# A change to a kernel

A Trainium2 kernel in Tile. Each change is traced through the code before it is run; then its result is given, and at the end why.

## The inputs

From the reference program:

~~~python
D_MODEL = 1024
BATCH = 1
SEQ = 2048
DEPTH = 1
G_GROUPS = 8
G_WIDTH = 512
G_HEAD = G_WIDTH // G_GROUPS
CHUNK = 128
R_WIDTH = 512
R_HEAD = 64
R_HEADS = R_WIDTH // R_HEAD
DECAY_LORA = 32
AAA_LORA = 32
GATE_LORA = 96
D_FF = 4 * D_MODEL
ALPHA = (2.0 * DEPTH) ** 0.25
BETA = (8.0 * DEPTH) ** -0.25
LN_EPS = 1e-5
GN_EPS = 64e-5
R_SHIFT_COLS = 3 * R_WIDTH + DECAY_LORA + AAA_LORA + GATE_LORA
IN_COLS = 2 * G_WIDTH + R_SHIFT_COLS + 2 * D_MODEL
kernel_name = 'hybrid_gmlp_rwkv7_deepnorm_adaln'
_first_inputs = setup_inputs
~~~

## The kernel

This version passes the check below. Parts that the changes do not touch are left out, as marked.

~~~python
from contextlib import ExitStack
import concourse.bass as bass
import concourse.tile as tile
from concourse import mybir
from concourse.masks import make_identity
F32 = mybir.dt.float32
F32R = mybir.dt.float32r
AF = mybir.ActivationFunctionType
ALU = mybir.AluOpType
AX = mybir.AxisListType
PSUM = bass.MemoryType.PSUM
DRAM = bass.MemoryType.DRAM
P = 128
D = 1024
S = 2048
KT = D // P
TB = 512
NB = S // TB
HB = 256
C = 64
NC = HB // C
GW = 512
RW = 512
NP = 4
DFF = 4096
LN_EPS = 1e-5
GN_EPS = 64e-5
ALPHA = 2.0 ** 0.25
KAPPA = 0.6065306597126334
VCOLS = {}
# ... lines 31 to 40 left out
NV = _n
class Body:
    def __init__(self, tc, A, out, dbg=None, nblocks=NB):
        self.tc, self.nc, self.A, self.out = tc, tc.nc, A, out
        self.dbg = dbg or {}
        self.nblocks = nblocks
        with ExitStack() as ctx:
            self.ctx = ctx
            self.main()
    def pool(self, ctx, name, bufs=1, **kw):
        return ctx.enter_context(self.tc.tile_pool(name=name, bufs=bufs, **kw))
    def dump(self, key, ap):
        if key in self.dbg:
            self.nc.sync.dma_start(out=self.dbg[key], in_=ap)
    def main(self):
        nc, ctx = self.nc, self.ctx
        self.const = self.pool(ctx, "const")
        self.wp = self.pool(ctx, "wp")
        self.work = self.pool(ctx, "work")
        self.hp = self.pool(ctx, "hp")
        self.ps = self.pool(ctx, "ps", space=PSUM)
        self.dr = self.pool(ctx, "dr", bufs=2, space=DRAM)
        with ExitStack() as cs:
            self.sp = self.pool(cs, "setup", side="right", reuse_waits="tile")
            self.setup()
        for b in range(self.nblocks):
            self.block(b)
    def vec(self, name, i=0, w=1):
        o, _ = VCOLS[name]
        return self.vecs[:, o + i:o + i + w]
    def setup(self):
        nc, A, const = self.nc, self.A, self.const
        self.vecs = const.tile([P, NV], F32, name="vecs")
        nc.sync.dma_start(out=self.vecs, in_=A["vecs"])
        self.ident = const.tile([P, P], F32, name="ident")
        make_identity(nc, self.ident)
        strict_incl = const.tile([P, 2, C], F32, name="mask_e")
        incl_strict = const.tile([P, 2, C], F32, name="mask_o")
# ... lines 79 to 87 left out
        self.scanmask = const.tile([P, HB], F32, name="scanmask")
        nc.vector.memset(self.scanmask, 1.0)
        nc.vector.memset(self.scanmask.rearrange("p (c t) -> p c t", t=C)[:, :, 0:1], 0.0)
        self.neghalf = const.tile([P, 32], F32, name="neghalf")
        nc.gpsimd.memset(self.neghalf, -0.5)
        self.unit0 = const.tile([P, 16, 32], F32, name="unit0")
        nc.gpsimd.memset(self.unit0, 1.0)
        for q in (0, 1):
            r = slice(q * C, q * C + C)
            nc.gpsimd.affine_select(
                out=self.unit0[r], in_=self.unit0[r], pattern=[[1, 16], [-1, 32]], base=16 * q,
                channel_multiplier=0, compare_op=ALU.is_equal, fill=0.0)
        self.lora = const.tile([C, 2, RW], F32, name="lora")
        nc.sync.dma_start(out=self.lora, in_=A["lora"])
        self.gup = const.tile([96, RW], F32, name="gup")
        nc.sync.dma_start(out=self.gup, in_=A["w_gate_up"])
        self.ind = const.tile([P, NP, 8], F32, name="ind")
# ... lines 105 to 108 left out
        self.rkmat = const.tile([P, NP, P], F32, name="rkmat")
# ... lines 110 to 115 left out
        self.hv = const.tile([P, 16 + 4 * 6], F32, name="hv")
# ... lines 117 to 126 left out
        self.wsT = const.tile([P, 8, P], F32, name="wsT")
# ... lines 128 to 130 left out
        ones = self.work.tile([P, C], F32, name="ones", tag="t2", bufs=3)
        nc.vector.memset(ones, 1.0)
        self.spB = const.tile([P, 4, P], F32, name="spB")
        rs = self.ps.tile([P, 4, P], F32, name="rs", tag="mm", bufs=4)
# ... lines 135 to 142 left out
        self.bvB = const.tile([P, GW], F32, name="bvB")
        nc.sync.dma_start(out=self.bvB, in_=A["b_v"].partition_broadcast(P))
        self.carry = const.tile([P, 14], F32, name="carry")
        nc.vector.memset(self.carry, 0.0)
        self.Sc = [const.tile([P, NP, C], F32, name=f"Sc{i}") for i in range(2)]
        nc.vector.memset(self.Sc[0], 0.0)
        self.scur = 0
        sc = const.tile([P, KT], F32, name="silu")
# ... lines 151 to 154 left out
        sdram = self.dr.tile([KT, P], F32, name="sdram", tag="sdram", bufs=1)
        nc.sync.dma_start(out=sdram.rearrange("k p -> p k"), in_=sc, allow_slow_non_contiguous=True)
        self.siluB = self.sp.tile([P, D], F32, name="siluB")
        nc.sync.dma_start(out=self.siluB, in_=sdram.rearrange("k p -> (k p)").partition_broadcast(P))
        self.mod = const.tile([P, 48], F32, name="mod")
        self.mods(range(0, 16))
        self.mods(range(16, 48))
        self.sc1p = const.tile([P, 8], F32, name="sc1p")
        nc.vector.tensor_scalar(self.sc1p, self.mod[:, 8:16], 1.0, None, op0=ALU.add)
        self.dump("mod", self.mod)
        sc2p = const.tile([P, 8], F32, name="sc2p")
        nc.vector.tensor_scalar(sc2p, self.mod[:, 32:40], 1.0, None, op0=ALU.add)
        f = const.tile([P, 4, 8], F32, name="lnf")
# ... lines 168 to 174 left out
        g = const.tile([P, 2, 8], F32, name="gvec")
        nc.vector.tensor_scalar(g[:, 0], self.mod[:, 16:24], 0.5, None, op0=ALU.mult)
        nc.vector.tensor_mul(g[:, 1], self.mod[:, 16:24], self.vec("b_out", 0, 8))
        self.gdram = self.dr.tile([2, KT, P], F32, name="gdram", tag="gdram", bufs=1)
        nc.sync.dma_start(out=self.gdram.rearrange("a k p -> p a k"), in_=g, allow_slow_non_contiguous=True)
    def mods(self, tiles):
        nc = self.nc
        for n in tiles:
            w = self.wp.tile([P, D], F32, name="wada", tag="raw", bufs=3)
            nc.sync.dma_start(out=w, in_=self.A["w_ada"][n])
            junk = self.sp.tile([P, D], F32, name="junk", tag="junk", bufs=1)
            nc.vector.scalar_tensor_tensor(junk, w, 1.0, self.siluB, op0=ALU.mult, op1=ALU.mult,
                                           accum_out=self.mod[:, n:n + 1])
            nc.vector.tensor_add(self.mod[:, n:n + 1], self.mod[:, n:n + 1], self.vec("b_ada", n))
    def split(self, src, hi, lo, eng=None):
        nc = self.nc
        if eng == "v":
            nc.vector.tensor_copy(out=hi, in_=src)
        else:
            nc.scalar.copy(out=hi, in_=src)
        nc.vector.tensor_sub(lo, src, hi.bitcast(F32))
    def weights(self, src, n=D):
        raw = self.wp.tile([P, D], F32, name="wraw", tag="raw", bufs=3)
        self.nc.sync.dma_start(out=raw[:, :n], in_=src)
        hi = self.wp.tile([P, D], F32R, name="whi", tag="whi", bufs=2)
        lo = self.wp.tile([P, D], F32R, name="wlo", tag="wlo", bufs=2)
        self.split(raw[:, :n], hi[:, :n], lo[:, :n])
        return hi, lo
    def mm3(self, ps, wh, wl, xh, xl, start, stop):
        nc = self.nc
        nc.tensor.matmul(ps, lhsT=wh, rhs=xh, start=start, stop=False)
        nc.tensor.matmul(ps, lhsT=wh, rhs=xl, start=False, stop=False)
        nc.tensor.matmul(ps, lhsT=wl, rhs=xh, start=False, stop=stop)
    def fm(self, src, xs, m=P, kt=KT, koff=0):
        hi, lo = self.weights(src, kt * m)
        ps = self.ps.tile([P, TB], F32, name="fm_ps", tag="mm", bufs=4)
        for k in range(kt):
            self.mm3(ps[:m], hi[:, k * m:(k + 1) * m], lo[:, k * m:(k + 1) * m],
                     xs[0][:, koff + k], xs[1][:, koff + k], k == 0, k == kt - 1)
        return ps[:m]
    def rsqrt(self, out, var, eps, scale=1.0):
        nc = self.nc
        nc.vector.tensor_scalar(out, var, scale, eps, op0=ALU.mult, op1=ALU.add)
        nc.gpsimd.tensor_tensor(out=out, in0=out, in1=self.neghalf[:out.shape[0], :out.shape[1]], op=ALU.pow)
    def block(self, b):
        self.hT = self.load_h(b)
        with ExitStack() as c1:
            self.zp = self.pool(c1, f"z{b}", reuse_waits="tile")
            z = self.proj_rwkv(b)
            self.ya = self.zp.tile([P, 4, TB], F32, name="ya")
            with ExitStack() as c2:
                self.rp = self.pool(c2, f"r{b}", reuse_waits="tile")
                self.interleave([self.rwkv(b, z), self.side(b)])
            cr = ExitStack()
            self.lnp = self.pool(cr, f"ln{b}", reuse_waits="tile", side="right")
            with ExitStack() as c3:
                self.bp = self.pool(c3, f"b{b}", reuse_waits="tile")
                z1 = self.merge_out(b, z)
        with ExitStack() as c4:
            self.fp = self.pool(c4, f"f{b}", reuse_waits="tile")
            h2, res = self.second_input(z1)
            cr.close()
            self.fp = self.pool(c4, f"g{b}", reuse_waits="tile")
            self.ff(b, h2, res)
    def interleave(self, gens):
        live = list(gens)
        while live:
            for g in list(live):
                try:
                    next(g)
                except StopIteration:
                    live.remove(g)
    def load_h(self, b):
        nc = self.nc
        hi = self.hp.tile([P, KT, TB], F32R, name="h_hi", tag="hi")
        lo = self.hp.tile([P, KT, TB], F32R, name="h_lo", tag="lo")
        for j in range(4):
            raw = self.wp.tile([P, 2, TB], F32, name="xraw", tag="raw", bufs=3)
            nc.sync.dma_start(out=raw, in_=self.A["xT"][b, j])
            for kk in range(2):
                k = 2 * j + kk
                t = self.work.tile([P, TB], F32, name="ht", tag="t2", bufs=3)
                nc.scalar.activation(t, raw[:, kk], AF.Identity, scale=self.sc1p[:, k:k + 1], bias=self.mod[:, k:k + 1])
                self.split(t, hi[:, k], lo[:, k], "v")
        return hi, lo
    def shift_mix(self, ps, m, bias, mu, i, out):
        nc = self.nc
        zr = self.work.tile([P, TB + 1], F32, name="zraw", tag="zraw", bufs=2)[:m]
        nc.gpsimd.tensor_copy(out=zr[:, 0:1], in_=self.carry[:m, i:i + 1])
        nc.scalar.activation(zr[:, 1:], ps, AF.Identity, bias=bias)
        nc.gpsimd.tensor_copy(out=self.carry[:m, i:i + 1], in_=zr[:, TB:TB + 1])
        d = self.work.tile([P, TB], F32, name="zd", tag="t2", bufs=3)[:m]
        nc.vector.tensor_sub(d, zr[:, 0:TB], zr[:, 1:])
        nc.vector.scalar_tensor_tensor(out, d, mu, zr[:, 1:], op0=ALU.mult, op1=ALU.add)
    def proj_rwkv(self, b):
        nc, A, zp = self.nc, self.A, self.zp
        z = {}
        xwa = zp.tile([C, TB], F32, name="xwa")
        self.shift_mix(self.fm(A["w_xwa"], self.hT, m=C), C, self.vec("b_xwa")[:C], self.vec("mu_xwa")[:C], 12, xwa)
        nc.scalar.activation(xwa[0:32], xwa[0:32], AF.Tanh)
        xg = zp.tile([96, TB], F32, name="xg")
        self.shift_mix(self.fm(A["w_xg"], self.hT, m=96), 96, self.vec("b_xg")[:96], self.vec("mu_xg")[:96], 13, xg)
        nc.scalar.activation(xg, xg, AF.Tanh, scale=0.5)
        nc.vector.tensor_scalar(xg, xg, 0.5, 0.5, op0=ALU.mult, op1=ALU.add)
        z["xwa"], z["xg"] = xwa, xg
        for p in range(NP):
            for j, kind in enumerate("rkv"):
                i = 4 * j + p
                t = zp.tile([P, TB], F32, name=f"z{kind}{p}")
                self.shift_mix(self.fm(A["w_rkv"][i], self.hT), P, self.vec("b_rkv", i), self.vec("mu_rkv", i), i, t)
                z[kind, p] = t
        if b == 0:
            self.dump("zr0", z["r", 0])
            self.dump("zk3", z["k", 3])
        return z
    def rwkv(self, b, z):
        for h in range(TB // HB):
            yield from self.rwkv_half(b, h, z)
    def rwkv_half(self, b, h, z):
        nc, rp, ps = self.nc, self.rp, self.ps
        work = rp
        ts = slice(h * HB, h * HB + HB)
        E, O = slice(0, C), slice(C, P)
        half = (E, O)
        ch = lambda ap: ap.rearrange("p (c t) -> p c t", t=C)
        G = [rp.tile([P, NP, NC, P], F32, name=f"G{i}", tag=f"G{i}") for i in range(2)]
        AB = rp.tile([P, NP, NC, P], F32, name="AB", tag="AB")
        BK = rp.tile([P, NP, NC, P], F32, name="BK", tag="BK")
        PC = rp.tile([P, NC, NP], F32, name="PC", tag="PC")
        ksqs = []
        pst = lambda shape, name: ps.tile(shape, F32, name=name, tag="rw", bufs=2)
        ca, cr = (0, C), (C, 0)
        for p in range(NP):
            fs = slice(p * P, p * P + P)
            zr, zk, zv = (z[kind, p][:, ts] for kind in "rkv")
            w1 = lambda name, bufs=1: work.tile([P, HB], F32, name=name, tag=name, bufs=bufs)
            ua = pst([P, 2, HB], "ua")
            nc.tensor.matmul(ua[:, 0], lhsT=self.lora[:, 0, fs], rhs=z["xwa"][:, ts], start=True, stop=True)
            nc.tensor.matmul(ua[:, 1], lhsT=self.lora[:, 1, fs], rhs=z["xwa"][:, ts], start=True, stop=True)
# ... lines 314 to 320 left out
            pt = work.tile([P, NC, C + 1], F32, name="pt", tag="pt", bufs=2)
# ... lines 322 to 330 left out
            bk = work.tile([P, NC, P], F32, name="bk", tag="bk", bufs=2)
# ... lines 332 to 340 left out
            ksq = work.tile([P, HB], F32, name="ksq", tag="ksq", bufs=4)
# ... lines 342 to 364 left out
        ssq = work.tile([8, HB], F32, name="ssq", tag="ssq", bufs=1)
        nc.vector.tensor_scalar(ssq, ssp, 1e-24, None, op0=ALU.max)
        sqd = self.dr.tile([8, NC, C], F32, name="sqd", tag="sqd")
        nc.gpsimd.dma_start(out=sqd, in_=ch(ssq))
        abd = self.dr.tile([2, NP * NC, C, C], F32, name="abd", tag="abd")
# ... lines 370 to 372 left out
        L = work.tile([P, 32, 32], F32, name="L", tag="L", bufs=1)
        rn = work.tile([P, 32], F32, name="rn", tag="rn", bufs=1)
        abl = abd.rearrange("i u s t -> (i u) s t")
        sql = sqd.rearrange("h c t -> (h c) t")
        for q in range(2):
            for f in range(2):
                lanes = slice(q * 64 + f * 32, q * 64 + f * 32 + 32)
# ... lines 380 to 382 left out
        nc.vector.reciprocal(rn, rn)
        nc.vector.tensor_mul(L, L, rn[:, None, :].to_broadcast([P, 32, 32]))
        nc.vector.memset(L.rearrange("p s t -> p (s t)")[:, 0::33], 1.0)
        T = work.tile([P, 16, 32], F32, name="T", tag="T", bufs=1)
        nc.scalar.copy(out=T, in_=self.unit0)
        for t in range(1, 32):
            n, w = min(16, t), (t if t < 16 else t + 1)
            tmp = work.tile([P, 16, 32], F32, name="tmp", tag="tmp", bufs=1)
            nc.vector.tensor_mul(tmp[:, :n, :w], T[:, :n, :w], L[:, :w, t][:, None, :].to_broadcast([P, n, w]))
            nc.vector.tensor_reduce(T[:, :n, t:t + 1], tmp[:, :n, :w], axis=AX.X, op=ALU.add)
            if t % 8 == 7:
                yield
        for q in range(2):
            r = half[q]
            nc.vector.tensor_mul(T[r], T[r], rn[r, 16 * q:16 * q + 16][:, :, None].to_broadcast([C, 16, 32]))
        td = self.dr.tile([2 * NP * NC, 2, 32, 32], F32, name="td", tag="td")
        for q in range(2):
            for f in range(2):
                lanes = slice(q * 64 + f * 32, q * 64 + f * 32 + 32)
                nc.gpsimd.dma_start(out=td[:, f, 16 * q:16 * q + 16], in_=T[lanes])
        U16 = NP * NC
        TT = rp.tile([P, U16, C], F32, name="TT", tag="TT")
# ... lines 405 to 410 left out
        T11 = work.tile([P, U16, 32], F32, name="T11", tag="tmp", bufs=1)
        zps = pst([P, U16, 32], "zps")
        Zs = work.tile([P, U16, 32], F32, name="Zs", tag="T", bufs=1)
# ... lines 414 to 431 left out
        Yt = rp.tile([P, NC, NP, C], F32, name="Yt", tag="Yt")
        for c in range(NC):
            cs = slice(h * HB + c * C, h * HB + c * C + C)
            Q = work.tile([P, 2, NP, C], F32, name="Q", tag="Q", bufs=2)
            vt = pst([P, 2, NP, C], "vt")
            for p in range(NP):
                for i in range(2):
                    nc.tensor.matmul(vt[half[1 - i], i, p], lhsT=z["v", p][half[i], cs], rhs=self.ident[half[i], half[i]],
# ... lines 440 to 449 left out
            xy = ps.tile([P, 2, NP, C], F32, name="xy", tag="xy", bufs=1)
            us = ps.tile([P, 2, NP, C], F32, name="us", tag="us", bufs=1)
# ... lines 452 to 455 left out
            Xs = work.tile([P, NP, C], F32, name="Xs", tag="Xs", bufs=1)
# ... lines 457 to 467 left out
            St = work.tile([P, NP, C], F32, name="St", tag="St", bufs=2)
# ... lines 469 to 480 left out
        yv = Yt.rearrange("p c h i -> p (c h) i")
        st = work.tile([P, 2, 16], F32, name="gnst", tag="gnst", bufs=1)
        sq = rp.tile([P, 16, C], F32, name="gsq", tag="gsq")
        nc.vector.tensor_reduce(st[:, 0], yv, axis=AX.X, op=ALU.add)
        nc.vector.tensor_scalar(st[:, 0], st[:, 0], 1.0 / C, None, op0=ALU.mult)
        nc.vector.tensor_sub(yv, yv, st[:, 0][:, :, None].to_broadcast([P, 16, C]))
# ... lines 487 to 489 left out
        nc.vector.tensor_mul(yv, yv, st[:, 1][:, :, None].to_broadcast([P, 16, C]))
        for p in range(NP):
# ... lines 492 to 497 left out
            nc.tensor.matmul(gp, lhsT=self.gup[:, p * P:p * P + P], rhs=z["xg"][:, ts], start=True, stop=True)
            y1 = work.tile([P, HB], F32, name="y1", tag="t1", bufs=1)
            nc.scalar.activation(y1, yp, AF.Identity, scale=self.vec("gn_gain", p), bias=self.vec("gn_bias", p))
            nc.vector.tensor_add(y1, y1, z["k", p][:, ts])
            nc.vector.tensor_mul(z["r", p][:, ts], gp, y1)
            yield
        if b == 0 and h == 1:
            self.dump("yb0", z["r", 0])
            self.dump("yb3", z["r", 3])
    def side(self, b):
        nc, A, work, ps = self.nc, self.A, self.work, self.ps
        hi, lo = self.hT
        vps = [ps.tile([P, TB], F32, name=f"vps{t}", tag="mm", bufs=4) for t in range(4)]
        for j in range(4):
            wh, wl = self.weights(A["w_v"][j])
            for t in range(4):
                tk = slice(t * P, t * P + P)
                for kk in range(2):
                    k, w = 2 * j + kk, slice(kk * TB, kk * TB + TB)
                    self.mm3(vps[t], hi[:, k, tk], lo[:, k, tk], wh[:, w], wl[:, w], k == 0, k == KT - 1)
            yield
        ya = self.ya
        for t in range(4):
            v = work.tile([P, GW], F32, name="v", tag="t2", bufs=3)
            nc.vector.tensor_add(v, vps[t], self.bvB)
            nc.scalar.activation(v, v, AF.Gelu_apprx_tanh)
            st = work.tile([P, 6], F32, name="vst", tag="vst", bufs=2)
            mv = work.tile([P, 2], F32, name="vmv", tag="vmv", bufs=2)
            nc.vector.bn_stats(st, v)
            nc.vector.bn_aggr(mv, st)
            self.rsqrt(mv[:, 1:2], mv[:, 1:2], LN_EPS)
            nc.vector.tensor_scalar(v, v, mv[:, 0:1], mv[:, 1:2], op0=ALU.subtract, op1=ALU.mult)
            sp = ps.tile([P, 4, P], F32, name="sp", tag="mm", bufs=4)
            for g in range(8):
                r = slice((g % 2) * C, (g % 2) * C + C)
                nc.tensor.matmul(sp[r, g // 2], lhsT=v[:, g * C:g * C + C], rhs=self.wsT[:, g], start=True, stop=True)
            for dt in range(4):
                nc.vector.scalar_tensor_tensor(ya[:, dt, t * P:t * P + P], sp[:, dt], self.vec("g_ln_v", dt),
                                               self.spB[:, dt], op0=ALU.mult, op1=ALU.add)
            yield
        for n in range(4):
            pu = self.fm(A["w_u"][n], self.hT)
            u = work.tile([P, TB], F32, name="u", tag="t2", bufs=3)
            nc.scalar.activation(u, pu, AF.Gelu_apprx_tanh, bias=self.vec("b_u", n))
            nc.vector.tensor_mul(ya[:, n], ya[:, n], u)
            yield
        if b == 0:
            self.dump("ya", ya)
        self.gd = self.dr.tile([16, P, TB], F32, name="gd", tag="gd", bufs=2)
        for n in range(16):
            pg = self.fm(A["w_gate"][n], self.hT)
            g = work.tile([P, TB], F32, name="g", tag="t2", bufs=3)
            nc.scalar.activation(g, pg, AF.Tanh, scale=0.5, bias=self.b_gate_h[:, n:n + 1])
            nc.sync.dma_start(out=self.gd[n], in_=g)
            yield
    def merge_out(self, b, z):
        nc, A, work, ps, bp = self.nc, self.A, self.work, self.ps, self.bp
        yh = bp.tile([P, 8, TB], F32R, name="y_hi")
        yl = bp.tile([P, 8, TB], F32R, name="y_lo")
        for k in range(4):
            self.split(self.ya[:, k], yh[:, k], yl[:, k])
        for k in range(4):
            self.split(z["r", k], yh[:, 4 + k], yl[:, 4 + k])
        mh = self.hp.tile([P, KT, TB], F32R, name="m_hi", tag="hi")
        ml = self.hp.tile([P, KT, TB], F32R, name="m_lo", tag="lo")
        for n in range(8):
            pa = self.fm(A["w_a"][n], (yh, yl), kt=4)
            pb = self.fm(A["w_b"][n], (yh, yl), kt=4, koff=4)
            ga = bp.tile([P, 2, TB], F32, name="ga", tag="ga", bufs=2)
            nc.sync.dma_start(out=ga[:, 0], in_=self.gd[n])
            nc.sync.dma_start(out=ga[:, 1], in_=self.gd[8 + n])
            nc.vector.scalar_tensor_tensor(ga[:, 0], ga[:, 0], 1.0, pa, op0=ALU.add, op1=ALU.mult)
            nc.vector.scalar_tensor_tensor(ga[:, 1], ga[:, 1], 1.0, pb, op0=ALU.add, op1=ALU.mult)
            nc.vector.tensor_add(ga[:, 0], ga[:, 0], ga[:, 1])
            self.split(ga[:, 0], mh[:, n], ml[:, n])
        gB = self.lnp.tile([P, 2, D], F32, name="gB")
        nc.sync.dma_start(out=gB, in_=self.gdram.rearrange("a k p -> a (k p)").partition_broadcast(P))
        z1 = self.lnp.tile([P, 4, D], F32, name="z1")
        for nh in range(2):
            ns = slice(nh * TB, nh * TB + TB)
            ops = [ps.tile([P, TB], F32, name=f"ops{t}", tag="mm", bufs=4) for t in range(4)]
            for j in range(4):
                wh, wl = self.weights(A["w_out"][nh, j])
                for t in range(4):
                    tk = slice(t * P, t * P + P)
                    for kk in range(2):
                        k, w = 2 * j + kk, slice(kk * TB, kk * TB + TB)
                        self.mm3(ops[t], mh[:, k, tk], ml[:, k, tk], wh[:, w], wl[:, w], k == 0, k == KT - 1)
            for t in range(4):
                x = work.tile([P, TB], F32, name="xt", tag="t2", bufs=3)
                nc.sync.dma_start(out=x, in_=A["x"][b * TB + t * P:b * TB + t * P + P, ns])
                nc.vector.scalar_tensor_tensor(x, x, ALPHA, gB[:, 1, ns], op0=ALU.mult, op1=ALU.add)
                nc.vector.tensor_mul(z1[:, t, ns], ops[t], gB[:, 0, ns])
                nc.vector.tensor_add(z1[:, t, ns], z1[:, t, ns], x)
        if b == 0:
            self.dump("z1", z1)
        for t in range(4):
            self.normalize(z1[:, t], z1[:, t])
        return z1
    def normalize(self, out, src):
        nc, work = self.nc, self.work
        st = work.tile([P, 2, 6], F32, name="lst", tag="lst", bufs=2)
        mv = work.tile([P, 2], F32, name="lmv", tag="lmv", bufs=2)
        for i in range(2):
            nc.vector.bn_stats(st[:, i], src[:, i * TB:i * TB + TB])
        nc.vector.bn_aggr(mv, st)
        self.rsqrt(mv[:, 1:2], mv[:, 1:2], LN_EPS)
        nc.vector.tensor_scalar(out, src, mv[:, 0:1], mv[:, 1:2], op0=ALU.subtract, op1=ALU.mult)
    def second_input(self, z1):
        nc, work, ps, fp = self.nc, self.work, self.ps, self.fp
        h2 = (fp.tile([P, KT, TB], F32R, name="h2_hi"), fp.tile([P, KT, TB], F32R, name="h2_lo"))
        res = fp.tile([P, KT, TB], F32, name="res")
        f = self.lnf
        for k in range(KT):
            tp = ps.tile([P, TB], F32, name="tp", tag="mm", bufs=4)
            for t in range(4):
                nc.tensor.transpose(tp[:, t * P:t * P + P], z1[:, t, k * P:k * P + P], self.ident)
            h = work.tile([P, TB], F32, name="h2t", tag="t2", bufs=3)
            nc.scalar.activation(h, tp, AF.Identity, scale=f[:, 0, k:k + 1], bias=f[:, 1, k:k + 1])
            nc.scalar.activation(res[:, k], tp, AF.Identity, scale=f[:, 2, k:k + 1], bias=f[:, 3, k:k + 1])
            self.split(h, h2[0][:, k], h2[1][:, k], "v")
        return h2, res
    def ff(self, b, h2, res):
        nc, A, work, ps, fp = self.nc, self.A, self.work, self.ps, self.fp
        lnB = fp.tile([P, 2, D], F32, name="lnB")
        for i, name in enumerate(("ln2_g", "ln2_b")):
            nc.sync.dma_start(out=lnB[:, i], in_=A[name].partition_broadcast(P))
        for q in range(4):
            hh = [fp.tile([P, TB], F32R, name=f"hh{n}", tag="hh", bufs=10) for n in range(8)]
            hl = [fp.tile([P, TB], F32R, name=f"hl{n}", tag="hl", bufs=10) for n in range(8)]
            for n in range(8):
                pf = self.fm(A["w_ff1"][q * 8 + n], h2)
                r = work.tile([P, TB], F32, name="r", tag="t2", bufs=3)
                nc.scalar.activation(r, pf, AF.Relu, bias=self.vec("b_ff1", q * 8 + n))
                nc.scalar.activation(r, r, AF.Square)
                self.split(r, hh[n], hl[n], "v")
            for n in range(8):
                wh, wl = self.weights(A["w_ff2"][q, n])
                pf = ps.tile([P, TB], F32, name="ff2", tag="mm", bufs=4)
                for k in range(8):
                    w = slice(k * P, k * P + P)
                    self.mm3(pf, wh[:, w], wl[:, w], hh[k], hl[k], k == 0, k == 7)
                nc.vector.scalar_tensor_tensor(res[:, n], pf, self.mod[:, 40 + n:41 + n], res[:, n],
                                               op0=ALU.mult, op1=ALU.add)
        for t in range(4):
            y = fp.tile([P, D], F32, name="y", tag="y", bufs=2)
            for i in range(2):
                tp = ps.tile([P, TB], F32, name="tq", tag="mm", bufs=4)
                for k in range(4):
                    nc.tensor.transpose(tp[:, k * P:k * P + P], res[:, 4 * i + k, t * P:t * P + P], self.ident)
                nc.scalar.copy(out=y[:, i * TB:i * TB + TB], in_=tp)
            self.normalize(y, y)
            nc.vector.tensor_mul(y, y, lnB[:, 0])
            nc.vector.tensor_add(y, y, lnB[:, 1])
            nc.sync.dma_start(out=self.out[b * TB + t * P:b * TB + t * P + P], in_=y)
def arrange(np, inp):
    a = {}
    x = inp["x"][0]
    a["x"] = x
    a["xT"] = x.reshape(NB, TB, 4, 2, P).transpose(0, 2, 4, 3, 1)
    w = inp["w_in"][0]
    def cols(w, m=P):
        kt = w.shape[0] // P
        return w.reshape(kt, P, w.shape[1] // m, m).transpose(2, 1, 0, 3).reshape(w.shape[1] // m, P, kt * m)
    def rows(w):
        return w.reshape(4, 2, P, w.shape[1]).transpose(0, 2, 1, 3).reshape(4, P, 2 * w.shape[1])
    a["w_u"] = cols(w[:, :512])
    a["w_v"] = rows(w[:, 512:1024])
    a["w_rkv"] = cols(w[:, 1024:2560])
    a["w_xwa"] = cols(w[:, 2560:2624], 64)[0]
    a["w_xg"] = cols(w[:, 2624:2720], 96)[0]
    a["w_gate"] = cols(w[:, 2720:])
    a["w_a"] = cols(inp["w_branch_a"][0])
    a["w_b"] = cols(inp["w_branch_b"][0])
    wo = inp["w_out"][0]
    a["w_out"] = np.stack([rows(wo[:, :512]), rows(wo[:, 512:])])
    a["w_ff1"] = cols(inp["w_ff1"][0])
    a["w_ff2"] = np.stack([cols(inp["w_ff2"][0][q * D:(q + 1) * D]) for q in range(4)])
    a["w_ada"] = inp["w_ada"][0].T.reshape(48, P, D)
    a["wsT"] = inp["w_spatial"][0].transpose(2, 0, 1)
    a["b_spatial"] = inp["b_spatial"][0]
    lora = np.zeros((64, 2, 512), w.dtype)
    lora[:32, 0] = inp["w_decay_up"][0]
    lora[32:, 1] = inp["w_aaa_up"][0]
    a["lora"] = lora
    a["w_gate_up"] = inp["w_gate_up"][0]
    b_in, mu = inp["b_in"][0], inp["mu_shift"][0]
    a["b_v"] = b_in[512:1024]
    a["ln2_g"], a["ln2_b"] = inp["ln2_g"][0], inp["ln2_b"][0]
    vecs = np.zeros((P, NV), w.dtype)
    def put(name, v):
        o, n = VCOLS[name]
        if n == 1:
            vecs[:v.size, o] = v
        else:
            vecs[:, o:o + n] = v.reshape(n, P).T
    put("b_u", b_in[:512])
    put("b_rkv", b_in[1024:2560])
    put("b_xwa", b_in[2560:2624])
    put("b_xg", b_in[2624:2720])
    put("b_gate", b_in[2720:])
    put("mu_rkv", mu[:1536])
    put("mu_xwa", mu[1536:1600])
    put("mu_xg", mu[1600:])
    put("r_k", inp["r_k"][0].reshape(-1))
    put("c", inp["c"][0])
    for name in ("w0", "a0", "k_k", "k_a", "gn_gain", "gn_bias", "g_ln_v", "b_ln_v", "b_out",
                 "ln1_g", "ln1_b", "b_ff1", "b_ff2", "b_ada"):
        put(name, inp[name][0])
    a["vecs"] = vecs
    return {k: np.ascontiguousarray(v) for k, v in a.items()}
def kernel(**inputs):
# ... lines 710 to 714 left out
    A = {k: nc.dram_tensor(f"in_{k}_dram", v.shape, mybir.dt.from_np(v.dtype), kind="ExternalInput").ap()
         for k, v in arrays.items()}
    out = nc.dram_tensor("out_0_dram", (S, D), F32, kind="ExternalOutput").ap()
# ... lines 718 to 722 left out
~~~

## The check

Each version is built for the chip and then run in the instruction-level simulator with its race detector on. The run must end, and the outputs must be finite and agree with the reference within bounds. A version can fail by a data race, a semaphore race, a deadlock, NaN or inf, wrong values, a read of memory that it has not written, or a refusal by the build. The simulator fills memory that was never written with NaN and refuses most reads of bytes that still belong to an earlier tile. Tile gives a tile its slot at its first write; tiles of one tag take their slots in the order in which the code first writes them, while other ready work may be reordered; a deadlock over slots is found when the kernel is built.

## Change 1, to the kernel above

~~~diff
--- before.py
+++ after.py
@@ -16,7 +16,7 @@
 KT = D // P
 TB = 512
 NB = S // TB
-HB = 256
+HB = 128
 C = 64
 NC = HB // C
 GW = 512
@@ -57,14 +57,61 @@
         self.const = self.pool(ctx, "const")
         self.wp = self.pool(ctx, "wp")
         self.work = self.pool(ctx, "work")
-        self.hp = self.pool(ctx, "hp")
+        self.spill = {}
         self.ps = self.pool(ctx, "ps", space=PSUM)
         self.dr = self.pool(ctx, "dr", bufs=2, space=DRAM)
         with ExitStack() as cs:
             self.sp = self.pool(cs, "setup", side="right", reuse_waits="tile")
             self.setup()
-        for b in range(self.nblocks):
-            self.block(b)
+        self.run()
+    def run(self):
+        nb = self.nblocks
+        with ExitStack() as c:
+            self.open_h(c, 0)
+            self.go(self.proj_rwkv(0))
+            with ExitStack() as c2:
+                self.rp = self.pool(c2, "r0", reuse_waits="tile")
+                def fill():
+                    yield from self.side(0)
+                    if nb > 1:
+                        yield from self.proj_rwkv(1)
+                        yield from self.side(1)
+                self.weave(fill(), self.rwkv(0), 1.5)
+        for b in range(nb):
+            right = ExitStack()
+            self.lnp = self.pool(right, f"ln{b}", reuse_waits="tile", side="right")
+            with ExitStack() as c:
+                self.mp = self.pool(c, f"m{b}", reuse_waits="tile")
+                z1 = self.merge_out(b)
+            with ExitStack() as c:
+                self.fp = self.pool(c, f"f{b}", reuse_waits="tile")
+                h2, res = self.second_input(z1)
+                right.close()
+                if 0 < b < nb - 1:
+                    with ExitStack() as c2:
+                        self.open_h(c2, b + 1)
+                        self.go(self.proj_rwkv(b + 1))
+                        self.go(self.side(b + 1))
+                with ExitStack() as c2:
+                    self.gp = self.pool(c2, f"g{b}", reuse_waits="tile")
+                    if b < nb - 1:
+                        self.rp = self.pool(c2, f"r{b + 1}", reuse_waits="tile")
+                        self.weave(self.ff(b, h2, res), self.rwkv(b + 1), 2.5)
+                    else:
+                        self.go(self.ff(b, h2, res))
+    def open_h(self, c, b):
+        self.hp = self.pool(c, f"h{b}", reuse_waits="tile")
+    def go(self, gen):
+        for _ in gen:
+            pass
+    def weave(self, gen, bg, rate):
+        due = 0.0
+        for _ in gen:
+            due += rate
+            while due >= 1.0:
+                next(bg, None)
+                due -= 1.0
+        self.go(bg)
     def vec(self, name, i=0, w=1):
         o, _ = VCOLS[name]
         return self.vecs[:, o + i:o + i + w]
@@ -90,12 +137,12 @@
         nc.vector.memset(self.scanmask.rearrange("p (c t) -> p c t", t=C)[:, :, 0:1], 0.0)
         self.neghalf = const.tile([P, 32], F32, name="neghalf")
         nc.gpsimd.memset(self.neghalf, -0.5)
-        self.unit0 = const.tile([P, 16, 32], F32, name="unit0")
+        self.unit0 = const.tile([P, 8, 32], F32, name="unit0")
         nc.gpsimd.memset(self.unit0, 1.0)
-        for q in (0, 1):
-            r = slice(q * C, q * C + C)
+        for q in range(4):
+            r = slice(q * 32, q * 32 + 32)
             nc.gpsimd.affine_select(
-                out=self.unit0[r], in_=self.unit0[r], pattern=[[1, 16], [-1, 32]], base=16 * q,
+                out=self.unit0[r], in_=self.unit0[r], pattern=[[1, 8], [-1, 32]], base=8 * q,
                 channel_multiplier=0, compare_op=ALU.is_equal, fill=0.0)
         self.lora = const.tile([C, 2, RW], F32, name="lora")
         nc.sync.dma_start(out=self.lora, in_=A["lora"])
@@ -216,34 +263,6 @@
         nc = self.nc
         nc.vector.tensor_scalar(out, var, scale, eps, op0=ALU.mult, op1=ALU.add)
         nc.gpsimd.tensor_tensor(out=out, in0=out, in1=self.neghalf[:out.shape[0], :out.shape[1]], op=ALU.pow)
-    def block(self, b):
-        self.hT = self.load_h(b)
-        with ExitStack() as c1:
-            self.zp = self.pool(c1, f"z{b}", reuse_waits="tile")
-            z = self.proj_rwkv(b)
-            self.ya = self.zp.tile([P, 4, TB], F32, name="ya")
-            with ExitStack() as c2:
-                self.rp = self.pool(c2, f"r{b}", reuse_waits="tile")
-                self.interleave([self.rwkv(b, z), self.side(b)])
-            cr = ExitStack()
-            self.lnp = self.pool(cr, f"ln{b}", reuse_waits="tile", side="right")
-            with ExitStack() as c3:
-                self.bp = self.pool(c3, f"b{b}", reuse_waits="tile")
-                z1 = self.merge_out(b, z)
-        with ExitStack() as c4:
-            self.fp = self.pool(c4, f"f{b}", reuse_waits="tile")
-            h2, res = self.second_input(z1)
-            cr.close()
-            self.fp = self.pool(c4, f"g{b}", reuse_waits="tile")
-            self.ff(b, h2, res)
-    def interleave(self, gens):
-        live = list(gens)
-        while live:
-            for g in list(live):
-                try:
-                    next(g)
-                except StopIteration:
-                    live.remove(g)
     def load_h(self, b):
         nc = self.nc
         hi = self.hp.tile([P, KT, TB], F32R, name="h_hi", tag="hi")
@@ -267,30 +286,35 @@
         nc.vector.tensor_sub(d, zr[:, 0:TB], zr[:, 1:])
         nc.vector.scalar_tensor_tensor(out, d, mu, zr[:, 1:], op0=ALU.mult, op1=ALU.add)
     def proj_rwkv(self, b):
-        nc, A, zp = self.nc, self.A, self.zp
-        z = {}
-        xwa = zp.tile([C, TB], F32, name="xwa")
+        nc, A = self.nc, self.A
+        self.hT = self.load_h(b)
+        yield
+        xwa = self.work.tile([C, TB], F32, name="xwa", tag="t2", bufs=3)
         self.shift_mix(self.fm(A["w_xwa"], self.hT, m=C), C, self.vec("b_xwa")[:C], self.vec("mu_xwa")[:C], 12, xwa)
         nc.scalar.activation(xwa[0:32], xwa[0:32], AF.Tanh)
-        xg = zp.tile([96, TB], F32, name="xg")
+        xg = self.work.tile([96, TB], F32, name="xg", tag="t2", bufs=3)
         self.shift_mix(self.fm(A["w_xg"], self.hT, m=96), 96, self.vec("b_xg")[:96], self.vec("mu_xg")[:96], 13, xg)
         nc.scalar.activation(xg, xg, AF.Tanh, scale=0.5)
         nc.vector.tensor_scalar(xg, xg, 0.5, 0.5, op0=ALU.mult, op1=ALU.add)
-        z["xwa"], z["xg"] = xwa, xg
+        xd = self.dr.tile([TB // HB, C + 96, HB], F32, name="xd", tag="xd", bufs=2)
+        nc.gpsimd.dma_start(out=xd[:, 0:C].rearrange("h p t -> p h t"), in_=xwa.rearrange("p (h t) -> p h t", t=HB))
+        nc.gpsimd.dma_start(out=xd[:, C:].rearrange("h p t -> p h t"), in_=xg.rearrange("p (h t) -> p h t", t=HB))
+        yield
+        zd = self.dr.tile([NP, TB // HB, P, 3, HB], F32, name="zd", tag="zd", bufs=2)
         for p in range(NP):
-            for j, kind in enumerate("rkv"):
+            for j in range(3):
                 i = 4 * j + p
-                t = zp.tile([P, TB], F32, name=f"z{kind}{p}")
+                t = self.work.tile([P, TB], F32, name="zmix", tag="t2", bufs=3)
                 self.shift_mix(self.fm(A["w_rkv"][i], self.hT), P, self.vec("b_rkv", i), self.vec("mu_rkv", i), i, t)
-                z[kind, p] = t
-        if b == 0:
-            self.dump("zr0", z["r", 0])
-            self.dump("zk3", z["k", 3])
-        return z
-    def rwkv(self, b, z):
+                nc.gpsimd.dma_start(out=zd[p, :, :, j].rearrange("h p t -> p h t"),
+                                    in_=t.rearrange("p (h t) -> p h t", t=HB))
+                yield
+        self.spill["z", b] = (xd, zd)
+    def rwkv(self, b):
+        self.spill["yb", b] = self.dr.tile([NP, P, TB], F32, name="ybd", tag="ybd", bufs=2)
         for h in range(TB // HB):
-            yield from self.rwkv_half(b, h, z)
-    def rwkv_half(self, b, h, z):
+            yield from self.rwkv_half(b, h)
+    def rwkv_half(self, b, h):
         nc, rp, ps = self.nc, self.rp, self.ps
         work = rp
         ts = slice(h * HB, h * HB + HB)
@@ -302,15 +326,26 @@
         BK = rp.tile([P, NP, NC, P], F32, name="BK", tag="BK")
         PC = rp.tile([P, NC, NP], F32, name="PC", tag="PC")
         ksqs = []
+        xd, zd = self.spill["z", b]
+        xwa = rp.tile([C, HB], F32, name="xwa", tag="xwa")
+        nc.sync.dma_start(out=xwa, in_=xd[h, 0:C])
+        xg = rp.tile([96, HB], F32, name="xg", tag="xg")
+        nc.sync.dma_start(out=xg, in_=xd[h, C:])
+        ybd = self.spill["yb", b]
+        zq = []
+        for p in range(NP):
+            zt = rp.tile([P, 3, HB], F32, name="zq", tag="zq", bufs=NP + 2)
+            nc.sync.dma_start(out=zt, in_=zd[p, h])
+            zq.append(zt)
         pst = lambda shape, name: ps.tile(shape, F32, name=name, tag="rw", bufs=2)
         ca, cr = (0, C), (C, 0)
         for p in range(NP):
             fs = slice(p * P, p * P + P)
-            zr, zk, zv = (z[kind, p][:, ts] for kind in "rkv")
+            zr, zk, zv = (zq[p][:, j] for j in range(3))
             w1 = lambda name, bufs=1: work.tile([P, HB], F32, name=name, tag=name, bufs=bufs)
             ua = pst([P, 2, HB], "ua")
-            nc.tensor.matmul(ua[:, 0], lhsT=self.lora[:, 0, fs], rhs=z["xwa"][:, ts], start=True, stop=True)
-            nc.tensor.matmul(ua[:, 1], lhsT=self.lora[:, 1, fs], rhs=z["xwa"][:, ts], start=True, stop=True)
+            nc.tensor.matmul(ua[:, 0], lhsT=self.lora[:, 0, fs], rhs=xwa, start=True, stop=True)
+            nc.tensor.matmul(ua[:, 1], lhsT=self.lora[:, 1, fs], rhs=xwa, start=True, stop=True)
             sg = w1("sg")
             nc.scalar.activation(sg, ua[:, 0], AF.Tanh, scale=0.5, bias=self.w0_h[:, p:p + 1])
             at = w1("at")
@@ -374,32 +409,30 @@
         rn = work.tile([P, 32], F32, name="rn", tag="rn", bufs=1)
         abl = abd.rearrange("i u s t -> (i u) s t")
         sql = sqd.rearrange("h c t -> (h c) t")
-        for q in range(2):
+        for q in range(4):
             for f in range(2):
-                lanes = slice(q * 64 + f * 32, q * 64 + f * 32 + 32)
+                lanes = slice(q * 32 + f * 16, q * 32 + f * 16 + 16)
                 fr = slice(f * 32, f * 32 + 32)
                 nc.gpsimd.dma_start(out=L[lanes], in_=abl[:, fr, fr])
                 nc.gpsimd.dma_start(out=rn[lanes], in_=sql[:, fr])
+        yield
         nc.vector.reciprocal(rn, rn)
         nc.vector.tensor_mul(L, L, rn[:, None, :].to_broadcast([P, 32, 32]))
         nc.vector.memset(L.rearrange("p s t -> p (s t)")[:, 0::33], 1.0)
-        T = work.tile([P, 16, 32], F32, name="T", tag="T", bufs=1)
-        nc.scalar.copy(out=T, in_=self.unit0)
+        T = work.tile([P, 8, 32], F32, name="T", tag="T", bufs=1)
+        nc.vector.tensor_mul(T, self.unit0, rn[:, None, :].to_broadcast([P, 8, 32]))
         for t in range(1, 32):
-            n, w = min(16, t), (t if t < 16 else t + 1)
-            tmp = work.tile([P, 16, 32], F32, name="tmp", tag="tmp", bufs=1)
+            n, w = min(8, t), (t if t < 8 else t + 1)
+            tmp = work.tile([P, 8, 32], F32, name="tmp", tag="tmp", bufs=1)
             nc.vector.tensor_mul(tmp[:, :n, :w], T[:, :n, :w], L[:, :w, t][:, None, :].to_broadcast([P, n, w]))
             nc.vector.tensor_reduce(T[:, :n, t:t + 1], tmp[:, :n, :w], axis=AX.X, op=ALU.add)
-            if t % 8 == 7:
+            if t % 4 == 3:
                 yield
-        for q in range(2):
-            r = half[q]
-            nc.vector.tensor_mul(T[r], T[r], rn[r, 16 * q:16 * q + 16][:, :, None].to_broadcast([C, 16, 32]))
         td = self.dr.tile([2 * NP * NC, 2, 32, 32], F32, name="td", tag="td")
-        for q in range(2):
+        for q in range(4):
             for f in range(2):
-                lanes = slice(q * 64 + f * 32, q * 64 + f * 32 + 32)
-                nc.gpsimd.dma_start(out=td[:, f, 16 * q:16 * q + 16], in_=T[lanes])
+                lanes = slice(q * 32 + f * 16, q * 32 + f * 16 + 16)
+                nc.gpsimd.dma_start(out=td[:, f, 8 * q:8 * q + 8], in_=T[lanes])
         U16 = NP * NC
         TT = rp.tile([P, U16, C], F32, name="TT", tag="TT")
         for i in range(2):
@@ -431,12 +464,12 @@
             self.dump("G1", G[1])
         Yt = rp.tile([P, NC, NP, C], F32, name="Yt", tag="Yt")
         for c in range(NC):
-            cs = slice(h * HB + c * C, h * HB + c * C + C)
+            cs = slice(c * C, c * C + C)
             Q = work.tile([P, 2, NP, C], F32, name="Q", tag="Q", bufs=2)
             vt = pst([P, 2, NP, C], "vt")
             for p in range(NP):
                 for i in range(2):
-                    nc.tensor.matmul(vt[half[1 - i], i, p], lhsT=z["v", p][half[i], cs], rhs=self.ident[half[i], half[i]],
+                    nc.tensor.matmul(vt[half[1 - i], i, p], lhsT=zq[p][half[i], 2, cs], rhs=self.ident[half[i], half[i]],
                                      start=True, stop=True)
             nc.scalar.copy(out=Q[O, 0], in_=vt[O, 0])
             nc.vector.tensor_copy(out=Q[E, 1], in_=vt[E, 1])
@@ -479,15 +512,15 @@
         if b == 0 and h == 0:
             self.dump("Yt", Yt)
         yv = Yt.rearrange("p c h i -> p (c h) i")
-        st = work.tile([P, 2, 16], F32, name="gnst", tag="gnst", bufs=1)
-        sq = rp.tile([P, 16, C], F32, name="gsq", tag="gsq")
+        st = work.tile([P, 2, NC * NP], F32, name="gnst", tag="gnst", bufs=1)
+        sq = rp.tile([P, NC * NP, C], F32, name="gsq", tag="L", bufs=1)
         nc.vector.tensor_reduce(st[:, 0], yv, axis=AX.X, op=ALU.add)
         nc.vector.tensor_scalar(st[:, 0], st[:, 0], 1.0 / C, None, op0=ALU.mult)
-        nc.vector.tensor_sub(yv, yv, st[:, 0][:, :, None].to_broadcast([P, 16, C]))
+        nc.vector.tensor_sub(yv, yv, st[:, 0][:, :, None].to_broadcast([P, NC * NP, C]))
         nc.scalar.activation(sq, yv, AF.Square)
         nc.vector.tensor_reduce(st[:, 1], sq, axis=AX.X, op=ALU.add)
         self.rsqrt(st[:, 1], st[:, 1], GN_EPS, 1.0 / C)
-        nc.vector.tensor_mul(yv, yv, st[:, 1][:, :, None].to_broadcast([P, 16, C]))
+        nc.vector.tensor_mul(yv, yv, st[:, 1][:, :, None].to_broadcast([P, NC * NP, C]))
         for p in range(NP):
             yp = pst([P, HB], "yp")
             for c in range(NC):
@@ -495,15 +528,13 @@
                     nc.tensor.matmul(yp[half[i], c * C:c * C + C], lhsT=Yt[half[1 - i], c, p],
                                      rhs=self.ident[half[1 - i], half[1 - i]], start=True, stop=True)
             gp = pst([P, HB], "gp")
-            nc.tensor.matmul(gp, lhsT=self.gup[:, p * P:p * P + P], rhs=z["xg"][:, ts], start=True, stop=True)
+            nc.tensor.matmul(gp, lhsT=self.gup[:, p * P:p * P + P], rhs=xg, start=True, stop=True)
             y1 = work.tile([P, HB], F32, name="y1", tag="t1", bufs=1)
             nc.scalar.activation(y1, yp, AF.Identity, scale=self.vec("gn_gain", p), bias=self.vec("gn_bias", p))
-            nc.vector.tensor_add(y1, y1, z["k", p][:, ts])
-            nc.vector.tensor_mul(z["r", p][:, ts], gp, y1)
-            yield
-        if b == 0 and h == 1:
-            self.dump("yb0", z["r", 0])
-            self.dump("yb3", z["r", 3])
+            nc.vector.tensor_add(y1, y1, zq[p][:, 1])
+            nc.vector.tensor_mul(zq[p][:, 0], gp, y1)
+            nc.gpsimd.dma_start(out=ybd[p, :, ts], in_=zq[p][:, 0])
+            yield
     def side(self, b):
         nc, A, work, ps = self.nc, self.A, self.work, self.ps
         hi, lo = self.hT
@@ -516,7 +547,7 @@
                     k, w = 2 * j + kk, slice(kk * TB, kk * TB + TB)
                     self.mm3(vps[t], hi[:, k, tk], lo[:, k, tk], wh[:, w], wl[:, w], k == 0, k == KT - 1)
             yield
-        ya = self.ya
+        ya = self.hp.tile([P, 4, TB], F32, name="ya", tag="ya")
         for t in range(4):
             v = work.tile([P, GW], F32, name="v", tag="t2", bufs=3)
             nc.vector.tensor_add(v, vps[t], self.bvB)
@@ -541,31 +572,35 @@
             nc.scalar.activation(u, pu, AF.Gelu_apprx_tanh, bias=self.vec("b_u", n))
             nc.vector.tensor_mul(ya[:, n], ya[:, n], u)
             yield
-        if b == 0:
-            self.dump("ya", ya)
-        self.gd = self.dr.tile([16, P, TB], F32, name="gd", tag="gd", bufs=2)
+        yad = self.dr.tile([P, 4, TB], F32, name="yad", tag="yad", bufs=2)
+        nc.gpsimd.dma_start(out=yad, in_=ya)
+        self.spill["ya", b] = yad
+        gd = self.dr.tile([16, P, TB], F32, name="gd", tag="gd", bufs=2)
+        self.spill["g", b] = gd
         for n in range(16):
             pg = self.fm(A["w_gate"][n], self.hT)
             g = work.tile([P, TB], F32, name="g", tag="t2", bufs=3)
             nc.scalar.activation(g, pg, AF.Tanh, scale=0.5, bias=self.b_gate_h[:, n:n + 1])
-            nc.sync.dma_start(out=self.gd[n], in_=g)
-            yield
-    def merge_out(self, b, z):
-        nc, A, work, ps, bp = self.nc, self.A, self.work, self.ps, self.bp
+            nc.gpsimd.dma_start(out=gd[n], in_=g)
+            yield
+    def merge_out(self, b):
+        nc, A, work, ps, bp = self.nc, self.A, self.work, self.ps, self.mp
         yh = bp.tile([P, 8, TB], F32R, name="y_hi")
         yl = bp.tile([P, 8, TB], F32R, name="y_lo")
-        for k in range(4):
-            self.split(self.ya[:, k], yh[:, k], yl[:, k])
-        for k in range(4):
-            self.split(z["r", k], yh[:, 4 + k], yl[:, 4 + k])
-        mh = self.hp.tile([P, KT, TB], F32R, name="m_hi", tag="hi")
-        ml = self.hp.tile([P, KT, TB], F32R, name="m_lo", tag="lo")
+        bp.tile([P, 8, TB], F32, name="gap")
+        mh = bp.tile([P, KT, TB], F32R, name="m_hi")
+        ml = bp.tile([P, KT, TB], F32R, name="m_lo")
+        gd = self.spill["g", b]
+        for k in range(8):
+            y = work.tile([P, TB], F32, name="yld", tag="t2", bufs=3)
+            nc.sync.dma_start(out=y, in_=self.spill["ya", b][:, k] if k < 4 else self.spill["yb", b][k - 4])
+            self.split(y, yh[:, k], yl[:, k])
         for n in range(8):
             pa = self.fm(A["w_a"][n], (yh, yl), kt=4)
             pb = self.fm(A["w_b"][n], (yh, yl), kt=4, koff=4)
             ga = bp.tile([P, 2, TB], F32, name="ga", tag="ga", bufs=2)
-            nc.sync.dma_start(out=ga[:, 0], in_=self.gd[n])
-            nc.sync.dma_start(out=ga[:, 1], in_=self.gd[8 + n])
+            nc.sync.dma_start(out=ga[:, 0], in_=gd[n])
+            nc.sync.dma_start(out=ga[:, 1], in_=gd[8 + n])
             nc.vector.scalar_tensor_tensor(ga[:, 0], ga[:, 0], 1.0, pa, op0=ALU.add, op1=ALU.mult)
             nc.vector.scalar_tensor_tensor(ga[:, 1], ga[:, 1], 1.0, pb, op0=ALU.add, op1=ALU.mult)
             nc.vector.tensor_add(ga[:, 0], ga[:, 0], ga[:, 1])
@@ -592,17 +627,19 @@
         if b == 0:
             self.dump("z1", z1)
         for t in range(4):
-            self.normalize(z1[:, t], z1[:, t])
+            zt = [z1[:, t, i * TB:i * TB + TB] for i in range(2)]
+            self.normalize(zt, zt)
         return z1
     def normalize(self, out, src):
         nc, work = self.nc, self.work
         st = work.tile([P, 2, 6], F32, name="lst", tag="lst", bufs=2)
         mv = work.tile([P, 2], F32, name="lmv", tag="lmv", bufs=2)
         for i in range(2):
-            nc.vector.bn_stats(st[:, i], src[:, i * TB:i * TB + TB])
+            nc.vector.bn_stats(st[:, i], src[i])
         nc.vector.bn_aggr(mv, st)
         self.rsqrt(mv[:, 1:2], mv[:, 1:2], LN_EPS)
-        nc.vector.tensor_scalar(out, src, mv[:, 0:1], mv[:, 1:2], op0=ALU.subtract, op1=ALU.mult)
+        for i in range(2):
+            nc.vector.tensor_scalar(out[i], src[i], mv[:, 0:1], mv[:, 1:2], op0=ALU.subtract, op1=ALU.mult)
     def second_input(self, z1):
         nc, work, ps, fp = self.nc, self.work, self.ps, self.fp
         h2 = (fp.tile([P, KT, TB], F32R, name="h2_hi"), fp.tile([P, KT, TB], F32R, name="h2_lo"))
@@ -618,10 +655,7 @@
             self.split(h, h2[0][:, k], h2[1][:, k], "v")
         return h2, res
     def ff(self, b, h2, res):
-        nc, A, work, ps, fp = self.nc, self.A, self.work, self.ps, self.fp
-        lnB = fp.tile([P, 2, D], F32, name="lnB")
-        for i, name in enumerate(("ln2_g", "ln2_b")):
-            nc.sync.dma_start(out=lnB[:, i], in_=A[name].partition_broadcast(P))
+        nc, A, work, ps, fp = self.nc, self.A, self.work, self.ps, self.gp
         for q in range(4):
             hh = [fp.tile([P, TB], F32R, name=f"hh{n}", tag="hh", bufs=10) for n in range(8)]
             hl = [fp.tile([P, TB], F32R, name=f"hl{n}", tag="hl", bufs=10) for n in range(8)]
@@ -631,6 +665,7 @@
                 nc.scalar.activation(r, pf, AF.Relu, bias=self.vec("b_ff1", q * 8 + n))
                 nc.scalar.activation(r, r, AF.Square)
                 self.split(r, hh[n], hl[n], "v")
+                yield
             for n in range(8):
                 wh, wl = self.weights(A["w_ff2"][q, n])
                 pf = ps.tile([P, TB], F32, name="ff2", tag="mm", bufs=4)
@@ -639,17 +674,28 @@
                     self.mm3(pf, wh[:, w], wl[:, w], hh[k], hl[k], k == 0, k == 7)
                 nc.vector.scalar_tensor_tensor(res[:, n], pf, self.mod[:, 40 + n:41 + n], res[:, n],
                                                op0=ALU.mult, op1=ALU.add)
+                yield
+        lnB = []
+        for name in ("ln2_g", "ln2_b"):
+            for i in range(2):
+                w = fp.tile([P, TB], F32, name=f"lnB{i}", tag="hh", bufs=10)
+                nc.sync.dma_start(out=w, in_=A[name][i * TB:i * TB + TB].partition_broadcast(P))
+                lnB.append(w)
         for t in range(4):
-            y = fp.tile([P, D], F32, name="y", tag="y", bufs=2)
+            y = []
             for i in range(2):
                 tp = ps.tile([P, TB], F32, name="tq", tag="mm", bufs=4)
                 for k in range(4):
                     nc.tensor.transpose(tp[:, k * P:k * P + P], res[:, 4 * i + k, t * P:t * P + P], self.ident)
-                nc.scalar.copy(out=y[:, i * TB:i * TB + TB], in_=tp)
+                yi = fp.tile([P, TB], F32, name="y", tag="hl", bufs=10)
+                nc.scalar.copy(out=yi, in_=tp)
+                y.append(yi)
             self.normalize(y, y)
-            nc.vector.tensor_mul(y, y, lnB[:, 0])
-            nc.vector.tensor_add(y, y, lnB[:, 1])
-            nc.sync.dma_start(out=self.out[b * TB + t * P:b * TB + t * P + P], in_=y)
+            for i in range(2):
+                nc.vector.tensor_mul(y[i], y[i], lnB[i])
+                nc.vector.tensor_add(y[i], y[i], lnB[2 + i])
+                nc.sync.dma_start(out=self.out[b * TB + t * P:b * TB + t * P + P, i * TB:i * TB + TB], in_=y[i])
+            yield
 def arrange(np, inp):
     a = {}
     x = inp["x"][0]
~~~

### Trace

1. Hunks in order.
 - `HB = 128`, so NC = 2 and there are four halves per block.
 - `main`/`run`/`weave`: pools h, r0, ln, m, f, g, r; `hp` becomes scoped.
 - `unit0` becomes [P,8,32] with four quarters.
 - `block` and `interleave` are removed.
 - `proj_rwkv` becomes a generator; xwa, xg and zmix use tag t2, with spills to DRAM `xd` and `zd`.
 - `rwkv_half` loads `xwa`, `xg` and `zq` (6 slots).
 - L, rn, T and td use 4x2 groups of 16 lanes; row scaling moves into T's start.
 - `gsq` takes tag L; the output goes to `ybd`.
 - `side`: `ya` in `hp`, spilled to `yad`; `gd` kept per block.
 - `merge_out` reloads and has an unwritten `gap` tile.
 - `normalize` takes lists; `ff` yields and puts lnB and y in tags hh and hl.

2. Are spills produced before use? `self.spill["z", b] = (xd, zd)` is set at the end of `proj_rwkv(b)`. Block 0 runs it through `go` before `rwkv(0)` starts. `fill` runs side(0), proj(1), side(1). Merge 0 therefore finds ya, g and yb of block 0, and ff(0) is woven with rwkv(1), whose z exists. At b=1, `0 < b < nb - 1` holds, so proj(2) and side(2) run before rwkv(2). At b=2 they run for block 3; at b=3 only ff runs. `weave` ends with `self.go(bg)`, so `yb` is complete before the next merge. Each key exists when read.

3. DRAM tiles: rwkv(0) was traced in full before zd(2) is written, so its reads precede that write. ybd(2), yad(2) and gd(2) come after merge 0. Writes use gpsimd DMA and reads use sync DMA. The Trainium skill's DMA page says queues do not order two DMAs and that the completion semaphore must be waited on; these are pool tiles, so Tile creates that wait.

4. Tag t2, three slots, in proj: first writes run d, xwa, d, xg, giving slots 0, 1, 2, 0. The fourth waits for the first d, whose reader is xwa's own `scalar_tensor_tensor`, already earlier. Then come d in slot 1 (after xwa's DMA) and zmix in 2 (after the second d). The middle trips alternate d and zmix and only wait backwards. No wait points forward.

5. Shapes of the spill: `xd[:, 0:C].rearrange("h p t -> p h t")` is [64,4,128]; the source is [64,(4 128)]. `xd[:, C:]` is [96,4,128]. `zd[p, :, :, j]` is [4,128,128] turned to [128,4,128]. The load `zd[p, h]` is [P,3,HB], equal to `zq`. Every j of 0..2 is written before the load.

6. zq rotation: half 0 takes slots 0-3; half 1 takes 4, 5, 0, 1. Tile 2 of half 1 waits for the `ybd` DMA of half 0's p=0, traced earlier. Does a sync wait there block a weight load that half 0 needs? Half 0 needs no weights traced later than itself, and PSUM tags are split: mm for the filler, rw/xy/us for the printed recurrence lines. The single-slot xg of half 1 waits for the last gp matmul of half 0, likewise earlier. No cycle is visible.

7. The triangular solve. Lanes: q*32+f*16, 16 units each; abl has 2*4*2 = 16 units, so 4*2*16 = 128 partitions are all filled. `base=8 * q` puts 1 at column 8q+i. T now starts as rn on that diagonal.
 - t=1: n=1, w=1 writes T[0,1] = T[0,0]*L[0,1]. In quarter 1, T[0,0] = 0, so 0 results.
 - t=8: n=8, w=9 includes T[i,8]*L[8,8]. The stride-33 memset made L[8,8] = 1, so quarter 1 row 0 keeps rn[8].
 - t=31: n=8, w=32; quarter 3 row 7 keeps rn[31].
 
 Is the removed final scale lost? Every column of a row is linear in that row's diagonal, and the removed scale multiplied by rn at the same global row (16q+i). Starting from rn gives the same product. `td[:, f, 8q:8q+8]` is [16,8,32] against T[lanes]; quarters cover rows 0-31.

8. Most of the lines from 405 to 431 are left out, as are most of 314 to 364; the printed part names `U16 = NP * NC` = 8, T11/Zs are [P,8,32], matching tags tmp and T. Group norm's literal 16s become NC*NP = 8. `gsq` is 2 KiB in the 4 KiB L slot; L's last printed reader is the t loop, before it.

9. Recurrence indices: `cs` is now local, c*64 within 128; `zq[p][half[i], 2, cs]` is the v part. `ts` spans h*128 and remains for `ybd[p, :, ts]`; h=3 ends at 512. `zq[p][:, 0]` is overwritten by the output, as r was earlier, after its printed uses.

10. Space in the ff phase. Bytes per partition: const 23296, wp 28672, work about 10624, f 49152, g 40960; r known part: G 8192, AB and BK 8192, zq 9216, L 4096, Q 4096, Yt, TT, St, ksq, bk 2048 each, pt 1056, the rest about 5350, total about 50400. Sum about 203100. Unprinted tiles are unknown, but the old peak bounds them: const 24832 + wp 28672 + work 10624 + h 32768 + z 36864 + r about 73050 = about 206800, and that fitted about 208 KiB. Unprinted tiles were thus at most about 6200, and HB-sized ones halve. The new peak is at most about 209300, below about 212,800. The merge phase needs 62592 + 90112 + 24576 even with `gap`, well under it.

11. The h pool: `load_h(1)` reuses single slots hi and lo; side(0) readers were traced before it. `ya` of side(1) waits for the `yad` DMA. `self.hT` changes only after side(0) ended, since `fill` is sequential.

12. ff tail: 32 hh tiles, then four lnB in the same 10-slot tag, same size; no later hh write competes. y pairs rotate hl through 8 tiles. `lnB[i]`, `lnB[2 + i]` match the append order g0, g1, b0, b1. `normalize` gets list halves for both callers. z1 is on the right-side pool, closed only after `second_input`.

13. `gap`: no write and no read, so no slot is needed and no unwritten byte is read. Whether the builder objects to it is not shown by any line; the verdict does not rest on that.

14. Forecast: no fault was reached. The riskiest new access is the `zq` load from `zd` while zq slots rotate across halves; `bufs=NP + 2` with release by the traced-earlier `ybd` DMA closes it. Residual doubt lies in unprinted lines and the tight space. The version is expected to pass.

Verdict before the run: it passes the check (chance of passing: 77 in 100).

### Result

The version passed the check.

## Why change 1 passed

A near version was refused by the build:

~~~text
ValueError: Not enough space for pool "r1" with 57.78125 kb per partition, max_allocated=0 in MemoryType.SB. There was 38.71875 kb per partition left
  Pool allocated at kernel.py:51
  line 750, in kernel: Body(tc, A, out)
  line 47, in __init__: with ExitStack() as ctx:
~~~

From that version to this one (the hunks that bear on the fault; 5 others are left out):

~~~diff
--- before.py
+++ after.py
@@ -58,5 +58,4 @@
         self.wp = self.pool(ctx, "wp")
         self.work = self.pool(ctx, "work")
-        self.xp = self.pool(ctx, "xp")
         self.spill = {}
         self.ps = self.pool(ctx, "ps", space=PSUM)
@@ -291,11 +290,14 @@
         self.hT = self.load_h(b)
         yield
-        xwa = self.xp.tile([C, TB], F32, name="xwa", tag="xwa")
+        xwa = self.work.tile([C, TB], F32, name="xwa", tag="t2", bufs=3)
         self.shift_mix(self.fm(A["w_xwa"], self.hT, m=C), C, self.vec("b_xwa")[:C], self.vec("mu_xwa")[:C], 12, xwa)
         nc.scalar.activation(xwa[0:32], xwa[0:32], AF.Tanh)
-        xg = self.xp.tile([96, TB], F32, name="xg", tag="xg")
+        xg = self.work.tile([96, TB], F32, name="xg", tag="t2", bufs=3)
         self.shift_mix(self.fm(A["w_xg"], self.hT, m=96), 96, self.vec("b_xg")[:96], self.vec("mu_xg")[:96], 13, xg)
         nc.scalar.activation(xg, xg, AF.Tanh, scale=0.5)
         nc.vector.tensor_scalar(xg, xg, 0.5, 0.5, op0=ALU.mult, op1=ALU.add)
+        xd = self.dr.tile([TB // HB, C + 96, HB], F32, name="xd", tag="xd", bufs=2)
+        nc.gpsimd.dma_start(out=xd[:, 0:C].rearrange("h p t -> p h t"), in_=xwa.rearrange("p (h t) -> p h t", t=HB))
+        nc.gpsimd.dma_start(out=xd[:, C:].rearrange("h p t -> p h t"), in_=xg.rearrange("p (h t) -> p h t", t=HB))
         yield
         zd = self.dr.tile([NP, TB // HB, P, 3, HB], F32, name="zd", tag="zd", bufs=2)
@@ -325,9 +327,13 @@
         PC = rp.tile([P, NC, NP], F32, name="PC", tag="PC")
         ksqs = []
-        xwa, xg, zd = self.spill["z", b]
+        xd, zd = self.spill["z", b]
+        xwa = rp.tile([C, HB], F32, name="xwa", tag="xwa")
+        nc.sync.dma_start(out=xwa, in_=xd[h, 0:C])
+        xg = rp.tile([96, HB], F32, name="xg", tag="xg")
+        nc.sync.dma_start(out=xg, in_=xd[h, C:])
         ybd = self.spill["yb", b]
         zq = []
         for p in range(NP):
-            zt = rp.tile([P, 3, HB], F32, name="zq", tag="zq", bufs=2 * NP)
+            zt = rp.tile([P, 3, HB], F32, name="zq", tag="zq", bufs=NP + 2)
             nc.sync.dma_start(out=zt, in_=zd[p, h])
             zq.append(zt)
@@ -436,7 +442,7 @@
                 nc.gpsimd.dma_start(out=TT[r, :, fr], in_=td[i * U16:(i + 1) * U16, f].rearrange("u j t -> j u t"))
             nc.gpsimd.memset(TT[i * C + 32:i * C + C, :, 0:32], 0.0)
-        T11 = work.tile([P, U16, 32], F32, name="T11", tag="T11", bufs=1)
+        T11 = work.tile([P, U16, 32], F32, name="T11", tag="tmp", bufs=1)
         zps = pst([P, U16, 32], "zps")
-        Zs = work.tile([P, U16, 32], F32, name="Zs", tag="Zs", bufs=1)
+        Zs = work.tile([P, U16, 32], F32, name="Zs", tag="T", bufs=1)
         tps = pst([P, U16, 32], "tps")
         for i in range(2):
@@ -508,5 +514,5 @@
         yv = Yt.rearrange("p c h i -> p (c h) i")
         st = work.tile([P, 2, NC * NP], F32, name="gnst", tag="gnst", bufs=1)
-        sq = rp.tile([P, NC * NP, C], F32, name="gsq", tag="gsq")
+        sq = rp.tile([P, NC * NP, C], F32, name="gsq", tag="L", bufs=1)
         nc.vector.tensor_reduce(st[:, 0], yv, axis=AX.X, op=ALU.add)
         nc.vector.tensor_scalar(st[:, 0], st[:, 0], 1.0 / C, None, op0=ALU.mult)
@@ -649,7 +657,4 @@
     def ff(self, b, h2, res):
         nc, A, work, ps, fp = self.nc, self.A, self.work, self.ps, self.gp
-        lnB = fp.tile([P, 2, D], F32, name="lnB")
-        for i, name in enumerate(("ln2_g", "ln2_b")):
-            nc.sync.dma_start(out=lnB[:, i], in_=A[name].partition_broadcast(P))
         for q in range(4):
             hh = [fp.tile([P, TB], F32R, name=f"hh{n}", tag="hh", bufs=10) for n in range(8)]
@@ -671,15 +676,25 @@
                                                op0=ALU.mult, op1=ALU.add)
                 yield
+        lnB = []
+        for name in ("ln2_g", "ln2_b"):
+            for i in range(2):
+                w = fp.tile([P, TB], F32, name=f"lnB{i}", tag="hh", bufs=10)
+                nc.sync.dma_start(out=w, in_=A[name][i * TB:i * TB + TB].partition_broadcast(P))
+                lnB.append(w)
         for t in range(4):
-            y = fp.tile([P, D], F32, name="y", tag="y", bufs=2)
+            y = []
             for i in range(2):
                 tp = ps.tile([P, TB], F32, name="tq", tag="mm", bufs=4)
                 for k in range(4):
                     nc.tensor.transpose(tp[:, k * P:k * P + P], res[:, 4 * i + k, t * P:t * P + P], self.ident)
-                nc.scalar.copy(out=y[:, i * TB:i * TB + TB], in_=tp)
+                yi = fp.tile([P, TB], F32, name="y", tag="hl", bufs=10)
+                nc.scalar.copy(out=yi, in_=tp)
+                y.append(yi)
             self.normalize(y, y)
-            nc.vector.tensor_mul(y, y, lnB[:, 0])
-            nc.vector.tensor_add(y, y, lnB[:, 1])
-            nc.sync.dma_start(out=self.out[b * TB + t * P:b * TB + t * P + P], in_=y)
+            for i in range(2):
+                nc.vector.tensor_mul(y[i], y[i], lnB[i])
+                nc.vector.tensor_add(y[i], y[i], lnB[2 + i])
+                nc.sync.dma_start(out=self.out[b * TB + t * P:b * TB + t * P + P, i * TB:i * TB + TB], in_=y[i])
+            yield
 def arrange(np, inp):
     a = {}
~~~

The narrowest place is the feed-forward phase, where `self.gp` and the pool `r1` stand above `const`, `wp`, `work` and the `f` pool. The rule comes from the build message: a pool must fit in the bytes left in its partition. The near version needed 57.78125 KiB with 38.71875 KiB left.

The differing lines move both numbers:
- Dropping `xp` frees 4 KiB: `xwa` and `xg` now use existing `t2` slots.
- Dropping the 8 KiB `lnB` tile and the two 4 KiB `y` slots frees 16 KiB of the `g` pool; their halves use tags `hh` and `hl`.
- That leaves 58.71875 KiB.
- In `r1`, `bufs=NP + 2` saves 3 KiB, T11 and Zs in tags `tmp` and `T` save 2 KiB, and `gsq` in tag `L` saves 2 KiB. The reloaded `xwa` and `xg` halves add 1 KiB, giving 51.78125 KiB.

About 6.94 KiB stay free. The slots are shared safely because each new tenant is first written after its predecessor's last printed use, and the pools order the reuse.

On a chip. No chip run of this version is shown, and a pass in the simulator leaves that open.

The trace in hindsight. Step 10 decided it, and its conclusion holds, but some of its counts are false.
- "the rest about 5350": T, tmp, Xs, six 512-byte tiles, rn, PC and gnst make about 6370, and "pt 1056" should be 1088 (two slots of 520 bytes, each padded to 544), so the printed r total is near 51490.
- "r about 73050": the old printed tiles sum to about 75100, so the old peak is near 208850 and the unprinted allowance near 4100.

The message implies 53024 bytes for r, inside the bound. Step 14 ranked the `zq` load first, while the near version fell to space. Steps 8 and 10 rested partly on left-out lines. The pass settles the `gap` doubt of step 13 and the space doubt.

To carry over. When a change stacks one phase's pool on another's, add up every open pool in bytes at that point, counting each tag once as its slot size times its bufs. Check too that tiles moved into a shared tag are first written after the earlier tenant's last use.
